# First-layer shift and scale modulation: packing the matmuls over PSUM column quadrants and folding the turn into a small summing matmul

A Trainium2 kernel in raw Bass, reviewed for correctness before it was run.

## The reference

~~~python
import jax, jax.numpy as jnp
from jax import lax
import numpy as np
D_MODEL = 1024
BATCH = 1
SEQ = 256
DEPTH = 1
DEC_BATCH = 1
DEC_SEQ = 32
PAST_LEN = 256
CHUNK = 64
EPS = 1e-6
D_POOL = D_MODEL // 2
POOL_WINDOWS = (2, 4, 8, 16)
POOL_GROUPS = len(POOL_WINDOWS)
POOL_GW = D_POOL // POOL_GROUPS
POOL_OUT_GW = D_MODEL // POOL_GROUPS
POOL_PAD = max(POOL_WINDOWS) - 1
D_CONV = D_MODEL // 2
CONV_WIDTH = 31
CONV_PAD = CONV_WIDTH - 1
N_EXPERTS = 32
TOP_K = 4
D_FF = D_MODEL
SWIGLU_LIMIT = 7.0
SWIGLU_ALPHA = 1.702
D_IN = D_POOL + 2 * D_CONV
kernel_name = "hybrid_pool_conformer_moe_stream_step"
def _rms_norm(x, g):
    xf = x.astype(jnp.float32)
    y = xf * lax.rsqrt(jnp.mean(xf * xf, axis=-1, keepdims=True) + EPS)
    return (y * g.astype(jnp.float32)).astype(x.dtype)
def _pool_mix(u, buf, pos0, pool_w, pool_scale):
    B, L, _ = u.shape
    full = jnp.concatenate([buf, u], axis=1)
    cs = jnp.cumsum(full.astype(jnp.float32), axis=1)
    cs = jnp.pad(cs, ((0, 0), (1, 0), (0, 0)))
    pos = pos0 + jnp.arange(L)
    outs = []
    for gi, w in enumerate(POOL_WINDOWS):
        seg = cs[:, :, gi * POOL_GW:(gi + 1) * POOL_GW]
        s = seg[:, POOL_PAD + 1:] - seg[:, POOL_PAD + 1 - w:POOL_PAD + 1 - w + L]
        cnt = jnp.minimum(pos + 1, w).astype(jnp.float32)
        mean = s / cnt[None, :, None]
        outs.append(mean - u[:, :, gi * POOL_GW:(gi + 1) * POOL_GW].astype(jnp.float32))
    pooled = jnp.stack(outs, axis=2).astype(u.dtype)
    y = jnp.einsum('blgc,gco->blgo', pooled, pool_w).reshape(B, L, D_MODEL)
    return y * pool_scale, full[:, -POOL_PAD:]
def _conv_mix(v, buf, conv_dw, conv_b, ln_g, ln_b, w_out_conv):
    a, g = v[..., :D_CONV], v[..., D_CONV:]
    u = a * jax.nn.sigmoid(g)
    full = jnp.concatenate([buf, u], axis=1)
    y = lax.conv_general_dilated(full, conv_dw[:, None, :], window_strides=(1,), padding='VALID',
                                 dimension_numbers=('NWC', 'WIO', 'NWC'),
                                 feature_group_count=D_CONV) + conv_b
    yf = y.astype(jnp.float32)
    mu = jnp.mean(yf, axis=-1, keepdims=True)
    var = jnp.mean(jnp.square(yf - mu), axis=-1, keepdims=True)
    yn = ((yf - mu) * lax.rsqrt(var + EPS) * ln_g + ln_b).astype(v.dtype)
    return jax.nn.silu(yn) @ w_out_conv, full[:, -CONV_PAD:]
def _moe(h, router_w, router_b, exp_w_gate, exp_b_gate, exp_w_up, exp_b_up, exp_w_down, exp_b_down):
    B, L, _ = h.shape
    t = h.reshape(B * L, D_MODEL)
    logits = (t @ router_w + router_b).astype(jnp.float32)
    top_vals, top_idx = lax.top_k(logits, TOP_K)
    top_w = jax.nn.softmax(top_vals, axis=-1)
    combine = jnp.sum(jax.nn.one_hot(top_idx, N_EXPERTS, dtype=jnp.float32) * top_w[..., None], axis=1)
    out = jnp.zeros((B * L, D_MODEL), jnp.float32)
    for e in range(N_EXPERTS):
        gt = jnp.minimum(t @ exp_w_gate[e] + exp_b_gate[e], SWIGLU_LIMIT)
        up = jnp.clip(t @ exp_w_up[e] + exp_b_up[e], -SWIGLU_LIMIT, SWIGLU_LIMIT)
        act = gt * jax.nn.sigmoid(SWIGLU_ALPHA * gt) * (up + 1.0)
        out = out + combine[:, e:e + 1] * (act @ exp_w_down[e] + exp_b_down[e]).astype(jnp.float32)
    return out.astype(h.dtype).reshape(B, L, D_MODEL)
def _layer(x, c, pool_buf, conv_buf, pos0, norm1_g, norm2_g, w_ada, b_ada, w_in, pool_w, pool_scale,
           conv_dw, conv_b, conv_ln_g, conv_ln_b, conv_w_out, gate_w, gate_b, w_out,
           router_w, router_b, exp_w_gate, exp_b_gate, exp_w_up, exp_b_up, exp_w_down, exp_b_down):
    B = x.shape[0]
    mod = (jax.nn.silu(c) @ w_ada + b_ada).reshape(B, 6, 1, D_MODEL)
    sh1, sc1, g1, sh2, sc2, g2 = mod[:, 0], mod[:, 1], mod[:, 2], mod[:, 3], mod[:, 4], mod[:, 5]
    h = _rms_norm(x, norm1_g) * (1.0 + sc1) + sh1
    proj = h @ w_in
    a, new_pool = _pool_mix(proj[..., :D_POOL], pool_buf, pos0, pool_w, pool_scale)
    b, new_conv = _conv_mix(proj[..., D_POOL:], conv_buf, conv_dw, conv_b, conv_ln_g, conv_ln_b, conv_w_out)
    gates = jax.nn.sigmoid(h @ gate_w + gate_b)
    merged = gates[..., :D_MODEL] * a + gates[..., D_MODEL:] * b
    x = x + g1 * (merged @ w_out)
    h2 = _rms_norm(x, norm2_g) * (1.0 + sc2) + sh2
    x = x + g2 * _moe(h2, router_w, router_b, exp_w_gate, exp_b_gate, exp_w_up, exp_b_up, exp_w_down, exp_b_down)
    return x, new_pool, new_conv
def setup_inputs(seed: int = 0) -> dict:
    key = jax.random.key(seed)
    ks = jax.random.split(key, 32)
    f32 = jnp.float32
    def nrm(k, shape, scale):
        return jax.random.normal(k, shape, f32) * scale
    D = D_MODEL
    return {
        "x_prompt": nrm(ks[0], (BATCH, SEQ, D), 1.0),
        "x_sample": nrm(ks[1], (DEC_BATCH, DEC_SEQ, D), 1.0),
        "state_pool": nrm(ks[2], (DEPTH, DEC_BATCH, POOL_PAD, D_POOL), 1.0),
        "state_conv": nrm(ks[3], (DEPTH, DEC_BATCH, CONV_PAD, D_CONV), 1.0),
        "c_prompt": nrm(ks[4], (BATCH, D), 1.0),
        "c_sample": nrm(ks[5], (DEC_BATCH, D), 1.0),
        "norm1_g": 1.0 + nrm(ks[6], (DEPTH, D), 0.02),
        "norm2_g": 1.0 + nrm(ks[7], (DEPTH, D), 0.02),
        "final_g": 1.0 + nrm(ks[8], (D,), 0.02),
        "w_ada": nrm(ks[9], (DEPTH, D, 6 * D), 0.3 * D ** -0.5),
        "b_ada": nrm(ks[10], (DEPTH, 6 * D), 0.02),
        "w_in": nrm(ks[11], (DEPTH, D, D_IN), D ** -0.5),
        "pool_w": nrm(ks[12], (DEPTH, POOL_GROUPS, POOL_GW, POOL_OUT_GW), POOL_GW ** -0.5),
        "pool_scale": 1.0 + nrm(ks[13], (DEPTH, D), 0.02),
        "conv_dw": nrm(ks[14], (DEPTH, CONV_WIDTH, D_CONV), CONV_WIDTH ** -0.5),
        "conv_b": nrm(ks[15], (DEPTH, D_CONV), 0.02),
        "conv_ln_g": 1.0 + nrm(ks[16], (DEPTH, D_CONV), 0.02),
        "conv_ln_b": nrm(ks[17], (DEPTH, D_CONV), 0.02),
        "conv_w_out": nrm(ks[18], (DEPTH, D_CONV, D), D_CONV ** -0.5),
        "gate_w": nrm(ks[19], (DEPTH, D, 2 * D), D ** -0.5),
        "gate_b": nrm(ks[20], (DEPTH, 2 * D), 0.02),
        "w_out": nrm(ks[21], (DEPTH, D, D), D ** -0.5),
        "router_w": nrm(ks[22], (DEPTH, D, N_EXPERTS), D ** -0.5),
        "router_b": nrm(ks[23], (DEPTH, N_EXPERTS), 0.01),
        "exp_w_gate": nrm(ks[24], (DEPTH, N_EXPERTS, D, D_FF), D ** -0.5),
        "exp_b_gate": nrm(ks[25], (DEPTH, N_EXPERTS, D_FF), 0.01),
        "exp_w_up": nrm(ks[26], (DEPTH, N_EXPERTS, D, D_FF), D ** -0.5),
        "exp_b_up": nrm(ks[27], (DEPTH, N_EXPERTS, D_FF), 0.01),
        "exp_w_down": nrm(ks[28], (DEPTH, N_EXPERTS, D_FF, D), D_FF ** -0.5),
        "exp_b_down": nrm(ks[29], (DEPTH, N_EXPERTS, D), 0.01),
    }
def reference(x_prompt, x_sample, state_pool, state_conv, c_prompt, c_sample,
              norm1_g, norm2_g, final_g, w_ada, b_ada, w_in, pool_w, pool_scale,
              conv_dw, conv_b, conv_ln_g, conv_ln_b, conv_w_out, gate_w, gate_b, w_out,
              router_w, router_b, exp_w_gate, exp_b_gate, exp_w_up, exp_b_up, exp_w_down, exp_b_down):
    xp, xs = x_prompt, x_sample
    Bp = x_prompt.shape[0]
    pool_p, conv_p, pool_s, conv_s = [], [], [], []
    for l in range(DEPTH):
        lp = (norm1_g[l], norm2_g[l], w_ada[l], b_ada[l], w_in[l], pool_w[l], pool_scale[l],
              conv_dw[l], conv_b[l], conv_ln_g[l], conv_ln_b[l], conv_w_out[l], gate_w[l], gate_b[l], w_out[l],
              router_w[l], router_b[l], exp_w_gate[l], exp_b_gate[l], exp_w_up[l], exp_b_up[l],
              exp_w_down[l], exp_b_down[l])
        zp = jnp.zeros((Bp, POOL_PAD, D_POOL), xp.dtype)
        zc = jnp.zeros((Bp, CONV_PAD, D_CONV), xp.dtype)
        xp, npp, ncp = _layer(xp, c_prompt, zp, zc, 0, *lp)
        xs, nps, ncs = _layer(xs, c_sample, state_pool[l], state_conv[l], PAST_LEN, *lp)
        pool_p.append(npp); conv_p.append(ncp); pool_s.append(nps); conv_s.append(ncs)
    y_prompt = _rms_norm(xp, final_g)
    y_sample = _rms_norm(xs, final_g)
    new_pool_prompt = jnp.stack(pool_p, axis=0)
    new_conv_prompt = jnp.stack(conv_p, axis=0)
    new_pool_sample = jnp.stack(pool_s, axis=0)
    new_conv_sample = jnp.stack(conv_s, axis=0)
    return (y_prompt, y_sample, new_pool_prompt, new_conv_prompt, new_pool_sample, new_conv_sample)
_drawn_inputs = setup_inputs
def setup_inputs(seed=0):
    import zlib
    import numpy as np
    out = dict(_drawn_inputs(seed))
    spreads = {}
    factors = {'state_pool': 3.946,
     'norm2_g': 4.665,
     'final_g': 8.887,
     'pool_scale': 7.116,
     'conv_b': 8.0,
     'conv_ln_g': 8.0,
     'conv_ln_b': 8.0,
     'gate_b': 8.0,
     'router_b': 4.356,
     'exp_b_gate': 31.609,
     'exp_b_up': 32.96,
     'exp_b_down': 64.0}
    for name, (base, spread) in spreads.items():
        noise = np.random.default_rng([zlib.crc32(name.encode()), seed]).standard_normal(out[name].shape)
        drawn = base * np.exp(spread * noise) if base else spread * noise
        out[name] = __import__('jax').numpy.asarray(drawn.astype(out[name].dtype))
    for name, factor in factors.items():
        out[name] = (out[name] * factor).astype(out[name].dtype)
    return out
~~~

## The kernel before

This version passed the check below.

Parts that the change does not touch are left out, as marked.

~~~python
from contextlib import ExitStack
import concourse.bass as bass
from concourse import mybir
F32 = mybir.dt.float32
I32 = mybir.dt.int32
ALU = mybir.AluOpType
ACT = mybir.ActivationFunctionType
AX = mybir.AxisListType.X
P = 128
D = 1024
KD = D // P
NP_TOK, NS_TOK = 256, 32
TOK = NP_TOK + NS_TOK
TT = 3
ROWS = [P, P, NS_TOK]
EPS = 1e-6
WINDOWS = (2, 4, 8, 16)
POOL_PAD = max(WINDOWS) - 1
WIDTH = 31
CONV_PAD = WIDTH - 1
DC = D // 2
CT = DC // P
E = 32
TOPK = 4
LIMIT = 7.0
FAR = 3.4028234e38
ALPHA = 1.702
SLOTS = 64
MAX_ITEMS_E = -(-TOK // SLOTS)
MAX_ITEMS = E + TOPK * TOK // SLOTS
N_TAB = MAX_ITEMS + 2
HALF = 512
PSEG = [(POOL_PAD, 0, NP_TOK), (2 * POOL_PAD + NP_TOK, NP_TOK, NS_TOK)]
CSEG = [(CONV_PAD, 0, NP_TOK), (2 * CONV_PAD + NP_TOK, NP_TOK, NS_TOK)]
PEXT = TOK + 2 * POOL_PAD
CEXT = TOK + 2 * CONV_PAD
CW = CEXT - CONV_PAD
RING = 12
SLOT = 2 * D
PIECES = 12
FRONT = ([("mod1", 0, i) for i in range(2)] + [("in", c, 0) for c in (4, 2)]
         + [("mod1", g, i) for g in range(1, 4) for i in range(2)] + [("in", c, 0) for c in (5, 3, 0, 1)]
         + [piece for c in range(8) for piece in (("gate", c, 0), ("ada", 1 + c // 4, 2 * c % 8), ("ada", 1 + c // 4, 2 * c % 8 + 1))]
         + [("pool", 0, 0)] + [("conv", h, 0) for h in range(2)] + [("out", q, h) for h in range(2) for q in range(2)])
N_FRONT = len(FRONT)
F_END = -(-N_FRONT // RING) * RING
USES = [len([f for f in range(N_FRONT) if f % RING == s]) for s in range(RING)]
CONV_SPLIT = 18
STATES_AT, MEAN_AT, VAR_AT = (1, 2), 5, 7
LAST_ORDER = (0, 2, 1)
OUT_ORDER = (0, 2, 1)
WO_BANK = ((4, 5), (7, 4), (6, 6))
H2T_BANK = ((0, 1), (0, 1), (2, 3))
C_N1, C_GB, C_PS, C_CB, C_LG, C_LB, N_COLS = 0, 8, 24, 32, 36, 40, 44
def build(nc, x_prompt, x_sample, state_pool, state_conv, c_prompt, c_sample, norm1_g, norm2_g, final_g,
          w_ada, b_ada, w_in, pool_w, pool_scale, conv_dw, conv_b, conv_ln_g, conv_ln_b, conv_w_out,
          gate_w, gate_b, w_out, router_w, router_b, exp_w_gate, exp_b_gate, exp_w_up, exp_b_up,
          exp_w_down, exp_b_down, y_prompt, y_sample, new_pool_p, new_conv_p, new_pool_s, new_conv_s):
    with ExitStack() as ctx:
        def sb(name, shape, dt=F32):
            return ctx.enter_context(nc.sbuf_tensor(name, shape, dt))
        def sem(name):
            return ctx.enter_context(nc.semaphore(name))
        ring = sb("ring", [P, RING, SLOT])
        x = sb("x", [P, TT, D])
        h2 = sb("h2", [P, TT, D])
        ident = sb("ident", [P, P])
        before = sb("before", [P, P])
        ones = sb("ones", [P, P])
        slot_no = sb("slot_no", [P, 2, SLOTS])
        ada_sel = sb("ada_sel", [12, 12, 32])
        bada = sb("bada", [12, HALF])
        n2rows = sb("n2rows", [64, HALF])
        stage = sb("stage", [N_COLS, P])
        c_stage = sb("c_stage", [2 * KD, P])
        c_cols = sb("c_cols", [P, 2 * KD])
        cols = sb("cols", [P, N_COLS])
        dwc = sb("dwc", [P, CT, 32])
        biases = sb("biases", [P, 2, D])
        rw = sb("rw", [P, KD, E])
        rb = sb("rb", [1, E])
        cT = sb("cT", [P, KD, 32])
        csig = sb("csig", [P, 16])
        shc = sb("shc", [P, 2 * KD])
        scc = sb("scc", [P, 2 * KD])
        invc = sb("invc", [P, CT, 16])
        stat = sb("stat", [P, 32])
        logit = sb("logit", [P, TT, E])
        rt = sb("rt", [P, 8, TT, E])
        top = sb("top", [P, TT, 8])
        routed = sb("routed", [P, 2, TT, E + 1])
        item_col = sb("item_col", [P, 2, TT])
        base = sb("base", [P, 2, E + 1])
        base_i = sb("base_i", [1, E + 1], I32)
        owner = rt[:, 3, :, :].rearrange("p t e -> p (t e)")[:, 0:N_TAB]
# ... lines 96 to 114 left out
        wsum = view(11640, 2, PEXT)
        rows = view(12276, 3, HALF)
        tmp = view(13812, CT, CW)
        act_c = view(9216, CT, TOK)
# ... lines 119 to 146 left out
        bank = [ctx.enter_context(nc.psum_tensor(f"bank{i}", [P, HALF], F32)) for i in range(8)]
# ... lines 148 to 266 left out
        mod_rows = nc.dram_tensor("mod_rows", (2, 2, 2 * D), F32, kind="Internal").ap()
# ... lines 268 to 276 left out
        wd_v = exp_w_down[0].rearrange("e (k p) n -> e p k n", p=P)
        def front_piece(f):
            kind, a, b = FRONT[f]
            slot = ring[:, f % RING, :]
# ... lines 281 to 291 left out
            return (wout_v[:, 4 * a:4 * a + 4, HALF * b:HALF * (b + 1)], slot.rearrange("p (k n) -> p k n", k=4))
        def front_ready(eng, f):
            eng.wait_ge(slot_ld[f % RING], 16 * (f // RING + 1))
        first_of = {}
        for f, (kind, a, b) in enumerate(FRONT):
            first_of.setdefault((kind, a), f)
        ada_piece = {(a, b): f for f, (kind, a, b) in enumerate(FRONT) if kind == "ada"}
        pool_stage = [biases[0:POOL_PAD, 0, 0:DC], biases[0:CONV_PAD, 0, DC:D]]
        dw_stage = biases[0:WIDTH, 1, 0:DC]
        out_stage = [biases[0:POOL_PAD, 1, DC:D], biases[0:POOL_PAD, 1, 0:DC],
                     biases[0:CONV_PAD, 0, DC:D], biases[0:CONV_PAD, 0, 0:DC]]
        def last_bank(t, hh):
            return bank[5][32 * hh:32 * hh + 32, :] if t == 2 else bank[(6, 3)[t] + hh][:, :]
        def turned(eng, i, t, half):
            eng.wait_ge(h2T_mm, 2 * i + 1 + half)
            r = ROWS[t]
            src = bank[H2T_BANK[t][half]][:, 0:4 * r].rearrange("p (k n) -> p k n", n=r)
            dst = h2T_s[:, 4 * half:4 * half + 4, :] if t == 2 else h2T[:, 4 * half:4 * half + 4, P * t:P * (t + 1)]
            if half == 0:
                nc.scalar.activation(dst, src, ACT.Copy).then_inc(h2T_ev[0], 1)
            else:
                nc.vector.tensor_copy(dst, src).then_inc(h2T_ev[1], 1)
        block = ctx.enter_context(nc.Block())
        @block.sync
        def _(sp):
            small = [(stage[at:at + k, :], src.rearrange("(k p) -> k p", p=P), cols_ld) for at, src, k in
                     ((C_N1, norm1_g[0], 8), (C_GB, gate_b[0], 16), (C_PS, pool_scale[0], 8), (C_CB, conv_b[0], 4),
                      (C_LG, conv_ln_g[0], 4), (C_LB, conv_ln_b[0], 4))]
            small += [(dw_stage, conv_dw[0], dw_ld), (pool_stage[0], state_pool[0, 0], st_ld),
                      (pool_stage[1], state_conv[0, 0], st_ld)]
            n2 = norm2_g[0].rearrange("(a j n) -> a j n", a=1, n=HALF)
            small += [(n2rows[32 * j + gg:32 * j + gg + 1, :], n2[:, j, :], n2_ld) for j in range(2) for gg in range(2)]
            small += [(rw[:, :, :], router_w[0].rearrange("(k p) e -> p k e", p=P), router_ld),
                      (rb[:, :], router_b[0:1, :], router_ld)]
# ... lines 326 to 328 left out
            for f in range(N_FRONT):
                if f >= RING:
                    sp.wait_ge(piece_used, f - RING + 1)
                src, dst = front_piece(f)
                sp.dma_start(dst, src).then_inc(slot_ld[f % RING], 16)
                for dst, src, done in small[3 * (f - 1):3 * f] if f else []:
                    sp.dma_start(dst, src).then_inc(done, 16)
            def expert(e, last_use):
                for i in range(PIECES):
                    sp.wait_ge(piece_used, last_use(i))
                    w = (wg_v, wu_v, wd_v)[i // 4]
                    sp.dma_start(ring[:, i, :].rearrange("p (k n) -> p k n", k=2),
                                 w[e][:, 2 * (i % 4):2 * (i % 4) + 2, :]).then_inc(slot_ld[i], 16)
            expert(0, lambda i: max(f for f in range(N_FRONT) if f % RING == i) + 1)
            sp.wait_ge(base_ready, 1)
            with sp.Fori(1, E) as e:
                at = sp.value_load(base_i[0:1, bass.ds(e, 1)], min_val=1, max_val=MAX_ITEMS)
                expert(e, lambda i: at * PIECES + (F_END - PIECES + i + 1))
            sp.dma_start(fgb, final_g.rearrange("(a d) -> a d", a=1).broadcast_to([P, D])).then_inc(fg_ld, 16)
            for i, t in enumerate(LAST_ORDER):
                sp.wait_ge(y_ready, i + 1)
                dst = y_sample[0] if t == 2 else y_prompt[0, P * t:P * (t + 1), :]
                sp.dma_start(dst, ybuf[0:ROWS[t], t, :]).then_inc(stored, 16)
            sp.wait_ge(stored, 16 * (4 + TT))
        @block.gpsimd
        def _(pool):
            g = nc.gpsimd
            n = [0]
            def step(ins):
                n[0] += 1
                ins.then_inc(chain_p, 1)
                pool.wait_ge(chain_p, n[0])
            step(g.memset(ident[:, :], 0.0))
            g.affine_select(out=ident[:, :], in_=ident[:, :], compare_op=ALU.not_equal, fill=1.0, base=0,
                            pattern=[[-1, P]], channel_multiplier=1).then_inc(const, 1)
            g.memset(ones[:, :], 1.0).then_inc(const, 1)
            g.memset(cT[:, :, :], 0.0).then_inc(const, 1)
            step(g.memset(ada_sel[:, :, :], 0.0))
            g.affine_select(out=ada_sel[:, :, :], in_=ada_sel[:, :, :], compare_op=ALU.not_equal, fill=1.0,
                            base=0, pattern=[[-1, 12], [0, 32]], channel_multiplier=1).then_inc(const, 1)
            g.memset(up_ext[:, :, 0:POOL_PAD], 0.0).then_inc(const, 1)
            step(g.memset(before[:, :], 1.0))
            g.affine_select(out=before[:, :], in_=before[:, :], compare_op=ALU.is_gt, fill=0.0, base=0,
                            pattern=[[1, P]], channel_multiplier=-1).then_inc(const, 1)
            step(g.iota(slot_i[:, :, :], pattern=[[0, 2], [1, SLOTS]], base=0, channel_multiplier=0))
            step(g.tensor_copy(slot_no[:, :, :], slot_i[:, :, :]))
            step(g.iota(part_i, pattern=[[0, SLOTS]], base=0, channel_multiplier=1))
            step(g.tensor_copy(part_no[:, :], part_i))
            for w in range(CT):
                step(g.tensor_scalar(invc[:, w, :], slot_no[:, 0, 0:16], 1.0, float(WINDOWS[w]), ALU.add, ALU.min))
            g.memset(dwc[:, :, :], 0.0).then_inc(const, 1)
            for w in range(CT):
                pool.wait_ge(pu_ready, w + 1)
                if w == 0:
                    pool.wait_ge(hist_ready, 1)
                    pool.wait_ge(mod_ready, 1)
                src = up_ext[:, w, :]
                for d in range(w + 1):
                    lo = (1 << (d + 1)) - 1
                    dst = wsum[:, d % 2, :]
                    step(g.tensor_tensor(dst[:, lo:], src[:, lo:], src[:, lo - (1 << d):PEXT - (1 << d)], ALU.add))
                    src = dst
# ... lines 391 to 414 left out
                for i in range(PIECES):
                    pool.wait_ge(slot_ld[i], (e + (USES[i] + 1)) * 16)
                    pool.sem_inc(weights_ready, 1)
        @block.scalar
        def _(act):
            a = nc.scalar
            for at, src in ((0, c_prompt[0]), (KD, c_sample[0])):
                act.dma_start(c_stage[at:at + KD, :], src.rearrange("(k p) -> k p", p=P)).then_inc(c_ld, 16)
            act.dma_start(bada[:, :], b_ada[0].rearrange("(k n) -> k n", n=HALF)).then_inc(ada_ld, 16)
            act.wait_ge(c_cols_ready, 1)
            a.activation(csig[:, :], c_cols[:, :], ACT.Sigmoid).then_inc(csig_ready, 1)
            act.wait_ge(zeroed, 1)
            act.wait_ge(x_ld, 32)
            for t in range(TT):
                r = ROWS[t]
                a.activation(view(2304 + D * t, D)[0:r, :], x[0:r, t, :], ACT.Square,
                             accum_out=stat[0:r, t:t + 1]).then_inc(ssq, 1)
            act.wait_ge(mean2, 1)
            a.activation(stat[:, 4:7], stat[:, 8:11], ACT.Sqrt).then_inc(sqrt_ready, 1)
            for g in range(4):
                act.wait_ge(ada_mm, g + 1)
                if g >= 2:
                    act.wait_ge(modT, g - 1)
                cs = slice(256 * (g % 2), 256 * (g % 2) + 256)
                a.activation(rows[0:64, 0, cs], bank[4][0:64, cs], ACT.Copy).then_inc(rows_ready, 1)
            act.wait_ge(stT, 1)
            act.wait_ge(xn_ready, 3)
            act.wait_ge(xT, KD)
            a.activation(up_ext[:, :, NP_TOK + POOL_PAD:NP_TOK + 2 * POOL_PAD],
                         bank[6][:, 0:CT * 32].rearrange("p (c n) -> p c n", n=32)[:, :, 0:POOL_PAD],
                         ACT.Copy).then_inc(hist_ready, 1)
            a.activation(uc_ext[:, :, NP_TOK + CONV_PAD:NP_TOK + 2 * CONV_PAD],
                         bank[6][:, 128:128 + CT * 32].rearrange("p (c n) -> p c n", n=32)[:, :, 0:CONV_PAD],
                         ACT.Copy).then_inc(hist_ready, 1)
            for n in range(12):
                if n in (0, 1, 4, 5):
                    c = n if n < 2 else n - 2
                    act.wait_ge(in_mm, n + 1)
                    ins = a.activation(sig_g[:, c, :], bank[n % 4][:, 0:TOK], ACT.Sigmoid)
                    ins.then_inc(sig_ready, 1)
                    act.wait_ge(sig_ready, c + 1)
                elif n >= 8:
                    act.wait_ge(in_mm, n + 1)
                    for c0, t0, m in PSEG:
                        ins = a.activation(up_ext[:, n - 8, c0:c0 + m], bank[n % 4][:, t0:t0 + m], ACT.Copy)
                    ins.then_inc(pu_ready, 1)
            for n in range(2 * KD):
                act.wait_ge(gate_mm, n + 1)
                a.activation(gates[:, n, :], bank[n % 4][:, 0:TOK], ACT.Sigmoid,
                             bias=cols[:, C_GB + n:C_GB + n + 1]).then_inc(gate_ev, 1)
                if n in STATES_AT:
                    for i in range(2 * (n - STATES_AT[0]), 2 * (n - STATES_AT[0]) + 2):
                        act.wait_ge(outT, i + 1)
                        a.activation(out_stage[i], bank[6 + i % 2][0:(POOL_PAD, CONV_PAD)[i // 2], :],
                                     ACT.Copy).then_inc(out_ev, 1)
                elif n == STATES_AT[1] + 1:
                    for i, dst in enumerate((new_pool_p, new_pool_s, new_conv_p, new_conv_s)):
                        act.wait_ge(out_ev, i + 1)
                        act.dma_start(dst[0, 0], out_stage[i]).then_inc(stored, 16)
                elif n == MEAN_AT:
                    act.wait_ge(mean_mm, 1)
                    act.wait_ge(u_ready, CT)
                    a.activation(ln_mean, bank[6][:, 0:CW], ACT.Copy, scale=1.0 / DC).then_inc(mean_ready, 1)
                    act.wait_ge(cen_ready, 1)
                    a.activation(tmp[:, :, :], yc[:, :, :], ACT.Square).then_inc(sq_ready, 1)
                elif n == 9:
                    act.wait_ge(ada_mm, 5)
                    a.activation(rows[:, 1, :], bank[4][:, :], ACT.Copy).then_inc(rows_ready, 1)
                    act.wait_ge(rows_ready, 5)
                    for j in range(4):
                        act.dma_start(mod_rows[0][:, HALF * j:HALF * (j + 1)], rows[32 * j:32 * j + 2, 1, :]) \
                            .then_inc(rows_out[0], 16)
                elif n == VAR_AT:
                    act.wait_ge(chain_a, 1)
                    a.activation(ln_mean, ln_var, ACT.Sqrt).then_inc(std_ready, 1)
                elif n == VAR_AT + 1:
                    act.wait_ge(yn_ready, 1)
                    for c in range(CT):
                        a.activation(tmp[:, c, :], yc[:, c, :], ACT.Sigmoid, scale=cols[:, C_LG + c:C_LG + c + 1],
                                     bias=cols[:, C_LB + c:C_LB + c + 1]).then_inc(zsig_ready, 1)
            act.wait_ge(ada_mm, 6)
            a.activation(rows[:, 2, :], bank[5][:, :], ACT.Copy).then_inc(rows_ready, 1)
            def spread(buf, b, at, done):
                for gg, r in ((0, P), (1, NS_TOK)):
                    act.dma_start(buf[0:r, gg, :], mod_rows[b][gg:gg + 1, D * at:D * (at + 1)].broadcast_to([r, D])) \
                        .then_inc(done, 16)
            act.wait_ge(rows_out[0], 64)
            spread(g1b, 0, 0, spread_ld[0])
            act.wait_ge(a2rows, 1)
            for j in range(4):
                act.dma_start(mod_rows[1][:, HALF * j:HALF * (j + 1)], rows[32 * j:32 * j + 2, 2, :]) \
                    .then_inc(rows_out[1], 16)
            act.wait_ge(merged_ready, KD)
# ... lines 508 to 532 left out
            act.wait_ge(ohwT_mm, 1)
            a.activation(ohwT, bank[1][:, 0:TT * P], ACT.Copy).then_inc(ohwT_ev, 1)
            act.wait_ge(xg_mm, 1)
            a.activation(xg, bank[0][:, :], ACT.Copy).then_inc(xg_ev, 1)
            act.wait_ge(xgT_mm, 1)
            a.activation(xgT, bank[1][:, :], ACT.Copy).then_inc(xgT_ev, 1)
            act.sem_inc(y_ev, 1)
            act.wait_ge(base_ready, 1)
            items = act.value_load(base_i[0:1, E:E + 1], min_val=E, max_val=MAX_ITEMS)
            with act.Fori(0, items) as n:
                act.wait_ge(gate_read, n + 2)
                a.activation(gsig, gmin, ACT.Sigmoid, scale=ALPHA).then_inc(gsig_ready, 1)
                act.wait_ge(xg_mm, n + 2)
                a.activation(xg, bank[0][:, :], ACT.Copy).then_inc(xg_ev, 1)
                act.wait_ge(xgT_mm, n + 2)
                a.activation(xgT, bank[1][:, :], ACT.Copy).then_inc(xgT_ev, 1)
                act.wait_ge(ohwT_mm, n + 2)
                a.activation(ohwT, bank[1][:, 0:TT * P], ACT.Copy).then_inc(ohwT_ev, 1)
                act.wait_ge(y_mm, n + 1)
                a.activation(ysb, bank[5][:, :], ACT.Copy).then_inc(y_ev, 1)
            for i, t in enumerate(LAST_ORDER):
                r = ROWS[t]
                for hh in range(2):
                    act.wait_ge(x3_ready, 2 * i + hh + 1)
                    a.activation(ring[0:r, t, HALF * hh:HALF * (hh + 1)], x[0:r, t, HALF * hh:HALF * (hh + 1)],
                                 ACT.Square, accum_out=stat[0:r, 18 + 3 * hh + t:19 + 3 * hh + t]).then_inc(ssq3, 1)
                act.wait_ge(mean2, 2 + TT + i)
                a.activation(stat[:, 4 + t:5 + t], stat[:, 8 + t:9 + t], ACT.Sqrt).then_inc(sqrt_ready, 1)
        @block.vector
        def _(dve):
# ... lines 563 to 573 left out
            step(v.memset(stat[:, :], 0.0))
            v.memset(n2rows[:, :], 0.0).then_inc(zeroed, 1)
            dve.wait_ge(cT1, 1)
            v.tensor_copy(c_cols[:, :], bank[5][:, 0:2 * KD]).then_inc(c_cols_ready, 1)
            dve.wait_ge(csig_ready, 1)
            dve.wait_ge(c_cols_ready, 1)
            dve.wait_ge(const, 3)
            v.tensor_tensor(cT[:, :, 0:2], c_cols[:, :].rearrange("p (g k) -> p k g", g=2),
                            csig[:, :].rearrange("p (g k) -> p k g", g=2), ALU.mult).then_inc(cT_ready, 1)
            dve.wait_ge(ssq, TT)
            rstd(stat[:, 0:3], 1)
            for t in range(TT):
                r = ROWS[t]
                v.tensor_scalar(h2[0:r, t, :], x[0:r, t, :], stat[0:r, 4 + t:5 + t], None, ALU.mult).then_inc(xn_ready, 1)
            for k in range(KD):
                dve.wait_ge(xT, k + 1)
                v.tensor_copy(hT[:, k, :], bank[k % 4][:, 0:TOK]).then_inc(xT_ev, 1)
            dve.wait_ge(colT, 1)
            v.tensor_copy(cols[:, :], bank[5][:, 0:N_COLS]).then_inc(cols_ready, 1)
            dve.wait_ge(cols_ready, 1)
            v.memset(uc_ext[:, :, 0:CONV_PAD], 0.0).then_inc(hist0_ready, 1)
            dve.wait_ge(const, 7)
            v.reciprocal(invc[:, :, :], invc[:, :, :]).then_inc(mod_ready, 1)
            dve.wait_ge(xT_ev, KD)
            for g in range(4):
                dve.wait_ge(modT, g + 1)
                modv = bank[7][:, 128 * (g % 2):128 * (g % 2) + 128].rearrange("p (k m) -> p k m", k=2)
                step(v.tensor_copy(shc[:, 4 * g:4 * g + 4].rearrange("p (k g) -> p k g", k=2), modv[:, :, 0:2]))
                for gg in range(2):
                    ins = v.scalar_tensor_tensor(out=scc[:, 4 * g:4 * g + 4].rearrange("p (k g) -> p g k", k=2)[:, gg, :],
                                                 in0=modv[:, :, 32 + gg], scalar=1.0, in1=cols[:, C_N1 + 2 * g:C_N1 + 2 * g + 2],
                                                 op0=ALU.add, op1=ALU.mult)
                    step(ins) if gg == 0 else ins.then_inc(mod_ready, 1)
                dve.wait_ge(mod_ready, 2 + g)
                for k in range(2 * g, 2 * g + 2):
                    for gg, (t0, m) in enumerate(((0, NP_TOK), (NP_TOK, NS_TOK))):
                        ins = v.tensor_scalar(hT[:, k, t0:t0 + m], hT[:, k, t0:t0 + m], scc[:, 2 * k + gg:2 * k + gg + 1],
                                              shc[:, 2 * k + gg:2 * k + gg + 1], ALU.mult, ALU.add)
                    ins.then_inc(hT_ready, 1)
            dve.wait_ge(dwT, 1)
            dve.wait_ge(const, 7)
            v.tensor_copy(dwc[:, :, 0:WIDTH], bank[5][:, 0:CT * 32].rearrange("p (c n) -> p c n", n=32)[:, :, 0:WIDTH]) \
                .then_inc(dw_ready, 1)
            dve.wait_ge(hist_ready, 2)
            dve.wait_ge(hist0_ready, 1)
            steps = [0]
            def glu(tiles):
                for c in tiles:
                    m_in = c + 2 if c < 2 else c + 4
                    dve.wait_ge(in_mm, m_in + 1)
                    dve.wait_ge(sig_ready, c + 1)
                    for c0, t0, m in CSEG:
                        ins = v.tensor_tensor(uc_ext[:, c, c0:c0 + m], bank[m_in % 4][:, t0:t0 + m],
                                              sig_g[:, c, t0:t0 + m], ALU.mult)
                    ins.then_inc(u_ready, 1)
            def conv(tiles, k0, k1):
                for k in range(k0, k1):
                    for c in tiles:
                        if k:
                            dve.wait_ge(conv_step, steps[0] - 1)
                        tap = dwc[:, c, k:k + 1]
                        if k == 0:
                            ins = v.tensor_scalar(yc[:, c, :], uc_ext[:, c, 0:CW], tap, cols[:, C_CB + c:C_CB + c + 1],
                                                  ALU.mult, ALU.add)
                        else:
                            ins = v.scalar_tensor_tensor(out=yc[:, c, :], in0=uc_ext[:, c, k:k + CW], scalar=tap,
                                                         in1=yc[:, c, :], op0=ALU.mult, op1=ALU.add)
# ... lines 641 to 663 left out
            for c in range(CT):
                ins = v.tensor_scalar(yc[:, c, :], yc[:, c, :], cols[:, C_LG + c:C_LG + c + 1],
                                      cols[:, C_LB + c:C_LB + c + 1], ALU.mult, ALU.add)
                step(ins)
            dve.wait_ge(pooled_ready, CT)
# ... lines 669 to 675 left out
            v.memset(h2[:, 2, :], 0.0).then_inc(h2_zero, 1)
            dve.wait_ge(rows_ready, 6)
            dve.wait_ge(n2_ld, 64)
            v.scalar_tensor_tensor(out=rows[0:64, 2, :], in0=rows[0:64, 2, :], scalar=1.0, in1=n2rows[:, :],
                                   op0=ALU.add, op1=ALU.mult).then_inc(a2rows, 1)
            dve.wait_ge(gate_ev, 2 * KD)
# ... lines 682 to 694 left out
            def add_output(t, hh, src, done):
                r, gg, cs = ROWS[t], t // 2, slice(HALF * hh, HALF * (hh + 1))
                part = view(13812 + HALF * hh, HALF)[0:r, :]
                v.tensor_tensor(part, src, g1b[0:r, gg, cs], ALU.mult).then_inc(wo_ev, 1)
                wo_reads[0] += 1
                dve.wait_ge(wo_ev, wo_reads[0])
                v.tensor_tensor(x[0:r, t, cs], x[0:r, t, cs], part, ALU.add).then_inc(done, 1)
            for i, t in enumerate(OUT_ORDER):
                r, gg = ROWS[t], t // 2
# ... lines 704 to 724 left out
                step(v.scalar_tensor_tensor(out=h2[0:r, t, :], in0=x[0:r, t, :], scalar=stat[0:r, 4 + t:5 + t],
                                            in1=a2b[0:r, gg, :], op0=ALU.mult, op1=ALU.mult))
                v.tensor_tensor(h2[0:r, t, :], h2[0:r, t, :], sh2b[0:r, gg, :], ALU.add).then_inc(h2_ready, 1)
                if i == 1:
                    dve.wait_ge(stored, 64)
# ... lines 730 to 744 left out
            step(ins)
            v.tensor_tensor(rt[:, 7, :, :], rt[:, 0, :, :], logit[:, :, :], ALU.not_equal).then_inc(sel_ready, 1)
            dve.wait_ge(sel_ready, 1)
            dve.wait_ge(exp_ready, 1)
# ... lines 749 to 852 left out
            def last_results(i, t):
                r = ROWS[t]
                dve.wait_ge(last_mm, i + 1)
                for hh in range(2):
                    cs = slice(HALF * hh, HALF * (hh + 1))
                    v.tensor_tensor(acc[0:r, t, cs], last_bank(t, hh), g2b[0:r, t // 2, cs], ALU.mult).then_inc(last_mul, 1)
                for hh in range(2):
                    cs = slice(HALF * hh, HALF * (hh + 1))
                    dve.wait_ge(last_mul, 2 * i + hh + 1)
                    v.tensor_tensor(x[0:r, t, cs], x[0:r, t, cs], acc[0:r, t, cs], ALU.add).then_inc(x3_ready, 1)
            def finish(i, t):
                r = ROWS[t]
# ... lines 865 to 879 left out
        def _(pe):
            mm, tr = nc.tensor.matmul, nc.tensor.transpose
            def keep_warm(count, out, src):
                for _ in range(count):
                    mm(out, ident[:, :], src, start=True, stop=True)
            pe.wait_ge(const, 4)
            pe.wait_ge(c_ld, 32)
            tr(bank[5][:, 0:2 * KD], c_stage[:, :], ident[0:2 * KD, 0:2 * KD]).then_inc(cT1, 1)
            def modulation(b, out, ks, used_before=0):
                for k in ks:
                    f = ada_piece[(b, k)]
                    front_ready(pe, f)
                    for j in range(4):
                        ins = mm(out[32 * j:32 * j + 32, :], cT[:, k, :], ring[:, f % RING, HALF * j:HALF * (j + 1)],
                                 start=(k == 0), stop=(k == KD - 1), skip_group_check=True)
                        if k == ks[0] and j == 0 and used_before:
                            ins.then_inc(piece_used, used_before)
                    ins.then_inc(ada_mm if k == KD - 1 else piece_used, 1)
                    if k == KD - 3:
                        for j in range(4):
                            mm(out[32 * j:32 * j + 32, :], ada_sel[:, 4 * b + j, :], bada[:, :], start=False, stop=False,
                               skip_group_check=True)
            pe.wait_ge(cT_ready, 1)
            pe.wait_ge(ada_ld, 16)
            def modulation1(g):
                cs = slice(256 * (g % 2), 256 * (g % 2) + 256)
                if g:
                    pe.wait_ge(rows_ready, g)
                for k in range(KD + 1):
                    for i in range(2):
                        f = FRONT.index(("mod1", g, i))
                        if k == 0:
                            front_ready(pe, f)
                        out = bank[4][32 * i:32 * i + 32, cs]
                        if k < KD:
                            ins = mm(out, cT[:, k, :], front_piece(f)[1][:, k, :], start=(k == 0), stop=False,
                                     skip_group_check=True)
                        else:
                            ins = mm(out, ada_sel[:, 2 * i + g // 2, :], bada[:, cs], start=False, stop=True,
                                     skip_group_check=True)
                ins.then_inc(ada_mm, 1)
            def turn_modulation1(g):
                pe.wait_ge(rows_ready, g + 1)
                if g:
                    pe.wait_ge(mod_ready, g + 1)
                for c in range(2):
                    at = 256 * (g % 2) + P * c
                    ins = tr(bank[7][:, 128 * (g % 2) + 64 * c:128 * (g % 2) + 64 * c + 64], rows[0:64, 0, at:at + P],
                             ident[0:64, 0:64])
                ins.then_inc(modT, 1)
            modulation1(0)
            pe.wait_ge(xn_ready, TT)
            for k in range(KD):
                if k >= 4:
                    pe.wait_ge(xT_ev, k - 3)
                for t in range(TT):
                    r = ROWS[t]
                    ins = tr(bank[k % 4][:, P * t:P * t + r], h2[0:r, t, P * k:P * (k + 1)], ident[0:r, 0:r])
                    if k == 0 and t == 0:
                        ins.then_inc(piece_used, 2)
                ins.then_inc(xT, 1)
            turn_modulation1(0)
            pe.wait_ge(c_cols_ready, 1)
            pe.wait_ge(cols_ld, 16 * 6)
            tr(bank[5][:, 0:N_COLS], stage[:, :], ident[0:N_COLS, 0:N_COLS]).then_inc(colT, 1)
            pe.wait_ge(xT_ev, KD)
            for g in range(4):
                for n in range(4):
                    f = first_of[("in", (4, 2)[n // 2])]
                    front_ready(pe, f)
                    for k in range(2 * g, 2 * g + 2):
                        pe.wait_ge(hT_ready, k + 1)
                        ins = mm(bank[n][:, 0:TOK], front_piece(f)[1][:, k, P * (n % 2):P * (n % 2 + 1)], hT[:, k, :],
                                 start=(k == 0), stop=(k == KD - 1))
                    if g == 3:
# ... lines 955 to 960 left out
            for c in range(CT):
                ins = tr(bank[5][:, 32 * c:32 * c + WIDTH], dw_stage[:, P * c:P * (c + 1)], ident[0:WIDTH, 0:WIDTH])
            ins.then_inc(dwT, 1)
            pe.wait_ge(st_ld, 32)
            for c in range(CT):
                tr(bank[6][:, 32 * c:32 * c + POOL_PAD], pool_stage[0][:, P * c:P * (c + 1)], ident[0:POOL_PAD, 0:POOL_PAD])
            for c in range(CT):
                ins = tr(bank[6][:, 128 + 32 * c:128 + 32 * c + CONV_PAD], pool_stage[1][:, P * c:P * (c + 1)],
                         ident[0:CONV_PAD, 0:CONV_PAD])
            ins.then_inc(stT, 1)
            for n in range(4, 12):
                f = first_of[("in", (4, 2, 5, 3, 0, 1)[n // 2])]
                w = front_piece(f)[1]
                front_ready(pe, f)
                m = n - 4
                if m in (0, 1, 4, 5):
                    pe.wait_ge(sig_ready, (m if m < 2 else m - 2) + 1)
                else:
                    pe.wait_ge(u_ready, (m - 2 if m < 4 else m - 4) + 1)
                for k in range(KD):
                    ins = mm(bank[n % 4][:, 0:TOK], w[:, k, P * (n % 2):P * (n % 2 + 1)], hT[:, k, :],
                             start=(k == 0), stop=(k == KD - 1))
                    if k == 0 and n % 2 == 0:
                        ins.then_inc(piece_used, 8 if n == 4 else 1)
                ins.then_inc(in_mm, 1)
            for n in range(2 * KD):
                f = first_of[("gate", n // 2)]
                w = front_piece(f)[1]
                front_ready(pe, f)
                if n < 4:
                    pe.wait_ge(pu_ready, n + 1)
                else:
                    pe.wait_ge(gate_ev, n - 3)
                for k in range(KD):
                    ins = mm(bank[n % 4][:, 0:TOK], w[:, k, P * (n % 2):P * (n % 2 + 1)], hT[:, k, :],
                             start=(k == 0), stop=(k == KD - 1))
                    if k == 0 and n in (0, 8):
# ... lines 998 to 1030 left out
            for m in range(KD):
# ... lines 1032 to 1036 left out
                mm(bank[m % 4][:, 0:TOK], w[:, m // 2, P * (m % 2):P * (m % 2 + 1)], pooled[:, m // 2, :],
                   start=True, stop=True).then_inc(pm_mm, 1)
            pe.wait_ge(act_c_ready, 1)
            for m in range(KD):
# ... lines 1041 to 1068 left out
            def turn(i, t):
                r = ROWS[t]
                pe.wait_ge(h2_ready, i + 1)
                for half in range(2):
# ... lines 1073 to 1079 left out
                    ins.then_inc(h2T_mm, 1)
            pe.wait_ge(rows_ready, 6)
            out_half(0, 0, 1)
            out_half(0, 1, 0)
# ... lines 1084 to 1227 left out
_INS = ["x_prompt", "x_sample", "state_pool", "state_conv", "c_prompt", "c_sample", "norm1_g", "norm2_g", "final_g",
# ... lines 1229 to 1231 left out
_OUTS = [(1, 256, 1024), (1, 32, 1024), (1, 1, 15, 512), (1, 1, 30, 512), (1, 1, 15, 512), (1, 1, 30, 512)]
def kernel(**inputs):
# ... lines 1234 to 1239 left out
    for name in _INS:
        a = _np.ascontiguousarray(inputs[name])
        arrays[f"in_{name}"] = a
        args.append(nc.dram_tensor(f"in_{name}", a.shape, _mybir.dt.from_np(a.dtype), kind="ExternalInput").ap())
    for i, shape in enumerate(_OUTS):
        args.append(nc.dram_tensor(f"out_{i}", shape, _mybir.dt.float32, kind="ExternalOutput").ap())
# ... lines 1246 to 1249 left out
~~~

## The change

The four first-norm modulation steps used two 32-partition column tiles with 256-column outputs and a separate matmul per shift and scale chunk. The new version streams shift and scale together as one 512-column moving operand and spreads the eight contraction tiles over all four 32-partition quadrants of bank 4, two per quadrant. A constant `tile_sum` matrix then adds the four partial sums and turns rows into columns in one matmul per 128 columns. Only eight columns of bank 7 are left for VectorE to read.

~~~diff
--- before.py
+++ after.py
@@ -67,8 +67,9 @@
         ident = sb("ident", [P, P])
         before = sb("before", [P, P])
         ones = sb("ones", [P, P])
         slot_no = sb("slot_no", [P, 2, SLOTS])
+        tile_sum = sb("tile_sum", [P, 2])
         ada_sel = sb("ada_sel", [12, 12, 32])
         bada = sb("bada", [12, HALF])
         n2rows = sb("n2rows", [64, HALF])
         stage = sb("stage", [N_COLS, P])
@@ -365,8 +366,13 @@
             g.memset(cT[:, :, :], 0.0).then_inc(const, 1)
             step(g.memset(ada_sel[:, :, :], 0.0))
             g.affine_select(out=ada_sel[:, :, :], in_=ada_sel[:, :, :], compare_op=ALU.not_equal, fill=1.0,
                             base=0, pattern=[[-1, 12], [0, 32]], channel_multiplier=1).then_inc(const, 1)
+            step(g.memset(tile_sum[:, :], 0.0))
+            for j in range(4):
+                ins = g.affine_select(out=tile_sum[:, :], in_=tile_sum[:, :], compare_op=ALU.not_equal, fill=1.0,
+                                      base=-32 * j, pattern=[[-1, 2]], channel_multiplier=1)
+                step(ins) if j < 3 else ins.then_inc(const, 1)
             g.memset(up_ext[:, :, 0:POOL_PAD], 0.0).then_inc(const, 1)
             step(g.memset(before[:, :], 1.0))
             g.affine_select(out=before[:, :], in_=before[:, :], compare_op=ALU.is_gt, fill=0.0, base=0,
                             pattern=[[1, P]], channel_multiplier=-1).then_inc(const, 1)
@@ -432,12 +438,11 @@
             act.wait_ge(mean2, 1)
             a.activation(stat[:, 4:7], stat[:, 8:11], ACT.Sqrt).then_inc(sqrt_ready, 1)
             for g in range(4):
                 act.wait_ge(ada_mm, g + 1)
-                if g >= 2:
-                    act.wait_ge(modT, g - 1)
-                cs = slice(256 * (g % 2), 256 * (g % 2) + 256)
-                a.activation(rows[0:64, 0, cs], bank[4][0:64, cs], ACT.Copy).then_inc(rows_ready, 1)
+                if g:
+                    act.wait_ge(modT, g)
+                a.activation(rows[:, 0, :], bank[4][:, :], ACT.Copy).then_inc(rows_ready, 1)
             act.wait_ge(stT, 1)
             act.wait_ge(xn_ready, 3)
             act.wait_ge(xT, KD)
             a.activation(up_ext[:, :, NP_TOK + POOL_PAD:NP_TOK + 2 * POOL_PAD],
@@ -591,18 +596,17 @@
             dve.wait_ge(colT, 1)
             v.tensor_copy(cols[:, :], bank[5][:, 0:N_COLS]).then_inc(cols_ready, 1)
             dve.wait_ge(cols_ready, 1)
             v.memset(uc_ext[:, :, 0:CONV_PAD], 0.0).then_inc(hist0_ready, 1)
-            dve.wait_ge(const, 7)
+            dve.wait_ge(const, 8)
             v.reciprocal(invc[:, :, :], invc[:, :, :]).then_inc(mod_ready, 1)
             dve.wait_ge(xT_ev, KD)
             for g in range(4):
                 dve.wait_ge(modT, g + 1)
-                modv = bank[7][:, 128 * (g % 2):128 * (g % 2) + 128].rearrange("p (k m) -> p k m", k=2)
-                step(v.tensor_copy(shc[:, 4 * g:4 * g + 4].rearrange("p (k g) -> p k g", k=2), modv[:, :, 0:2]))
+                step(v.tensor_copy(shc[:, 4 * g:4 * g + 4], bank[7][:, 0:4]))
                 for gg in range(2):
                     ins = v.scalar_tensor_tensor(out=scc[:, 4 * g:4 * g + 4].rearrange("p (k g) -> p g k", k=2)[:, gg, :],
-                                                 in0=modv[:, :, 32 + gg], scalar=1.0, in1=cols[:, C_N1 + 2 * g:C_N1 + 2 * g + 2],
+                                                 in0=bank[7][:, 4:8].rearrange("p (k g) -> p g k", k=2)[:, gg, :], scalar=1.0, in1=cols[:, C_N1 + 2 * g:C_N1 + 2 * g + 2],
                                                  op0=ALU.add, op1=ALU.mult)
                     step(ins) if gg == 0 else ins.then_inc(mod_ready, 1)
                 dve.wait_ge(mod_ready, 2 + g)
                 for k in range(2 * g, 2 * g + 2):
@@ -610,9 +614,9 @@
                         ins = v.tensor_scalar(hT[:, k, t0:t0 + m], hT[:, k, t0:t0 + m], scc[:, 2 * k + gg:2 * k + gg + 1],
                                               shc[:, 2 * k + gg:2 * k + gg + 1], ALU.mult, ALU.add)
                     ins.then_inc(hT_ready, 1)
             dve.wait_ge(dwT, 1)
-            dve.wait_ge(const, 7)
+            dve.wait_ge(const, 8)
             v.tensor_copy(dwc[:, :, 0:WIDTH], bank[5][:, 0:CT * 32].rearrange("p (c n) -> p c n", n=32)[:, :, 0:WIDTH]) \
                 .then_inc(dw_ready, 1)
             dve.wait_ge(hist_ready, 2)
             dve.wait_ge(hist0_ready, 1)
@@ -901,33 +905,31 @@
                                skip_group_check=True)
             pe.wait_ge(cT_ready, 1)
             pe.wait_ge(ada_ld, 16)
             def modulation1(g):
-                cs = slice(256 * (g % 2), 256 * (g % 2) + 256)
                 if g:
                     pe.wait_ge(rows_ready, g)
-                for k in range(KD + 1):
-                    for i in range(2):
-                        f = FRONT.index(("mod1", g, i))
-                        if k == 0:
-                            front_ready(pe, f)
-                        out = bank[4][32 * i:32 * i + 32, cs]
-                        if k < KD:
-                            ins = mm(out, cT[:, k, :], front_piece(f)[1][:, k, :], start=(k == 0), stop=False,
-                                     skip_group_check=True)
-                        else:
-                            ins = mm(out, ada_sel[:, 2 * i + g // 2, :], bada[:, cs], start=False, stop=True,
-                                     skip_group_check=True)
+                s0 = FRONT.index(("mod1", g, 0))
+                front_ready(pe, s0)
+                front_ready(pe, s0 + 1)
+                for k in range(KD):
+                    q = k % 4
+                    ins = mm(bank[4][32 * q:32 * q + 32, :], cT[:, k, :], ring[:, s0:s0 + 2, 256 * k:256 * k + 256],
+                             start=(k < 4), stop=(k >= 5), skip_group_check=True)
+                    if k == 3:
+                        for i in range(2):
+                            mm(bank[4][0:32, 256 * i:256 * i + 256], ada_sel[:, 2 * i + g // 2, :],
+                               bada[:, 256 * (g % 2):256 * (g % 2) + 256], start=False, stop=True, skip_group_check=True)
                 ins.then_inc(ada_mm, 1)
             def turn_modulation1(g):
                 pe.wait_ge(rows_ready, g + 1)
                 if g:
                     pe.wait_ge(mod_ready, g + 1)
-                for c in range(2):
-                    at = 256 * (g % 2) + P * c
-                    ins = tr(bank[7][:, 128 * (g % 2) + 64 * c:128 * (g % 2) + 64 * c + 64], rows[0:64, 0, at:at + P],
-                             ident[0:64, 0:64])
+                for i in range(4):
+                    ins = mm(bank[7][:, 2 * i:2 * i + 2], rows[:, 0, P * i:P * (i + 1)], tile_sum[:, :],
+                             start=True, stop=True)
                 ins.then_inc(modT, 1)
+            pe.wait_ge(const, 5)
             modulation1(0)
             pe.wait_ge(xn_ready, TT)
             for k in range(KD):
                 if k >= 4:
~~~

## The check

The check is the build for the chip, then a run in the instruction-level simulator with its race detector on. The run must end, and the outputs must be finite and agree with the reference within bounds. The ways it can end:

A. it passes
B. a data race: two accesses to the same memory (SBUF, PSUM or DRAM) that nothing orders, a PSUM bank conflict among them
C. a semaphore race: a wait that different increments can meet, or an increment or clear that is not ordered with a wait and can change what the wait sees
D. deadlock or hang: instructions wait on each other for ever, whether the build finds the cycle, the simulator stops, or the run times out
E. NaN or inf turns up in an output or on the way
F. wrong values: finite, but they differ from the reference by more than the check allows
G. a read of memory that was never written or still holds another tile's data, or an access out of bounds
H. the build refuses the kernel: no space, an operand or instruction that the hardware rules do not allow, or a check of the builder such as low-precision accumulation
I. the chip stops the program with an error

## The review, before the run

**Accumulation in bank 4.** `start=(k < 4)` gives each quadrant q = k % 4 its own first matmul over all 512 columns. By the Trainium skill's PSUM page, a first matmul clears bits per bank and quadrant, so the four groups do not disturb one another. Tiles k = 4..7 then add, and `modulation` already uses four quadrants of one bank this way.

The bias goes only to `bank[4][0:32, ...]` after k = 3. Quadrant 0's bits are set there by k = 0, so it adds once and k = 4 adds after it.

The flags are untidy. Bias has `stop=True`, yet k = 4 follows with `stop=False`, because `stop=(k >= 5)`. Quadrant 0's last write is therefore not marked last. The same page says the last-matmul flag has no effect on accumulation, and every one of these matmuls has `skip_group_check=True`. This is finite and correct unless the simulator's group check ignores that argument.

**Operand shape.** The moving operand `ring[:, s0:s0 + 2, 256 * k:256 * k + 256]` is [128, 2, 256] and the output is [32, 512]. Both have 512 free elements and the output fits one bank. The builder must compare sizes rather than dimensions. The mod1 pieces sit at FRONT positions (0,1), (4,5), (6,7), (8,9), all below RING = 12, so s0 is also the slot number. Both `front_ready` calls precede the reads.

**Layout.** Rows columns 0..255 hold shift and 256..511 hold scale. The turn computes out[m, n] = sum over q of rows[32q + n, 128i + m], with n the stream. Bank 7 columns 0..3 are shift as (k, g) and 4..7 are scale as (k, g). That matches the contiguous `shc` copy and the `"p (k g) -> p g k"` view for `scc`. The bias row `2 * i + g // 2` and its 256-column half are unchanged.

**tile_sum.** The select fills 1 where p = 32j + column, for j = 0..3. Each in-place pass but the last is chained by `step`, and the last increments `const`. The bias also lands in rows 2..31, but `tile_sum` never selects them.

**const counts.** The order is now ident 1, ones 2, cT 3, ada_sel 4, tile_sum 5, up_ext 6, before 7, dwc 8. PE waits 4 and then 5, and DVE waits 3 and then 8. GpSimd's read of the zeroed `up_ext` is covered through `mod_ready` 1, which follows `const` 8. PE's later use of `before` is covered through `mod_ready` as well, even if an unseen wait kept its old number.

**rows reuse.** The copy for step g now overwrites the whole row, and `if g: act.wait_ge(modT, g)` holds it until turn g-1 has read it. All 128 partitions of bank 4 are written before the copy, so there is no uninitialised read. The columns of `rows` are the same as before; only partitions 64..127 are added.

**Bank 4 reuse.** `pe.wait_ge(rows_ready, g)` holds `modulation1(g)` until copy g-1 is done. Turn 3 waits for `rows_ready` 4, so the later modulation in this bank is ordered too.

**Bank 7 reuse.** All steps share columns 0..7. Turn g waits for `mod_ready` g + 1, reached only after both scale operations of step g-1, so DVE has finished reading.

**Deadlock.** Copy g needs turn g-1, which needs copy g-1 and DVE step g-2. Turn 0 precedes the loop, so a cycle would need `modulation1(3)` ahead of turn 1 in the unseen lines. DVE's wait for `const` 8 depends only on GpSimd's start-up, which waits on nothing but its own chain.

**Completion and ring.** `ins` at the end is k = 7, and PE matmuls complete in program order, so `ada_mm` covers the bias and earlier quadrants. `piece_used` increments are untouched.

**Space.** `tile_sum` adds 8 bytes per partition. The visible tensors plus the known extent of the views come near 204 KiB of about 208 KiB, so the margin is small but probably sufficient.

Numerics change only in fp32 summing order. The least trusted place is the quadrant 0 flag sequence together with the [2, 256] moving operand.

A 0.82, B 0.03, C 0.02, D 0.02, E 0.01, F 0.03, G 0.02, H 0.04, I 0.01

Forecast: A.

## The result

The version passed the check.

## Which parts matter

Each of these was run through the same check:

- the change without its part at lines 369 to 369 (from `g.memset(up_ext[:, :, 0:POOL_PAD], 0.0).then_inc(const, 1)`) of the kernel before: read memory that it had not written, or went out of bounds ("RuntimeError: Attempt to read data for sbuf tensor tile_sum (id: 13) accessed memory that's uninitialized")
- the change without its part at lines 436 to 595 (from `if g >= 2:`) of the kernel before: read memory that it had not written, or went out of bounds ("RuntimeError: Attempt to read data for sbuf tensor arena (id: 42) accessed memory that's partially uninitialized")
- the change without its part at lines 905 to 930 (from `cs = slice(256 * (g % 2), 256 * (g % 2) + 256)`) of the kernel before: read memory that it had not written, or went out of bounds ("RuntimeError: Attempt to read data for psum tensor bank4 (id: 5) accessed memory that's partially uninitialized")

## Why

The change holds because every new reader has a new writer of the same size, the waits on the path, among them the tightened `modT` wait, cover the wider buffers, and the renumbered `const` wait still covers the `invc` writes. The check passed as a whole. The three runs with a part left out show writer and reader depending on each other; they do not test the waits one by one.

**The summing constant.** GpSimd zeroes `tile_sum` and sets a 1 at p = 32j + column for j = 0..3. The last select raises `const` to 5, and `pe.wait_ge(const, 5)` stands before `modulation1(0)`. Without the GpSimd part, the next increment (the `up_ext` memset) becomes the fifth, so this wait can still be met. The run then stopped on `tile_sum` as uninitialized.

**Renumbered `const`.** The `dwc` memset is now increment 8. The `invc` writes stand before it and after increment 7, so the first DVE wait had to become 8. Left at 7, nothing on that wait orders the reciprocal after the `invc` writes; this was not run on its own. The left-out part at lines 436 to 595 includes that wait, but its run stopped on the arena and does not decide the point. The second DVE wait follows the first on the same engine, so a 7 there would have done no harm (not run).

**Bank 4 and `rows`.** Quadrant q takes k = q with `start=(k < 4)` and then k = q + 4, over 512 columns. All 128 partitions of the bank are therefore written before `a.activation(rows[:, 0, :], bank[4][:, :], ACT.Copy)`. With the old TensorE code kept, step 0 writes 64 partitions and 256 columns, and the run stopped on `bank4` as partially uninitialized. With the old ScalarE copy kept, the new turn reads `rows` beyond what was copied, and the run stopped on the arena. `start=(k == 0)` would have left quadrants 1 to 3 without a first matmul (not run).

**Values.** The bias enters quadrant 0 only, after k = 0 has set its bits, so the sum over quadrants counts it once. In all four quadrants it would have counted four times (not run). Streams sit in rows 32q and 32q + 1, which `tile_sum` selects. Bank 7 columns 0..3 are shift and 4..7 scale, each as (k, g), which is what the DVE reads assume. The four `start=True` matmuls there clear bits, not data, and none accumulates.

**Reuse.** `modulation1(g)` waits for `rows_ready` g, so copy g-1 has left bank 4. Copy g waits for `modT` g, so turn g-1 has read `rows`. For g = 1 TensorE order already implies this: the code prints turn 0 before any place where `modulation1(1)` can stand. For g = 2 and 3 the explicit wait makes it independent of the omitted lines. Bank 7 lost its two halves, but turn g already waited for `mod_ready` g + 1. The reciprocal gives one count and each DVE step one more, so that value means step g-1 has finished reading.

**Not settled.** No run removes a single wait, changes the `stop` flags, or keeps only the old DVE reads of bank 7.

## On a chip

The Trainium skill's PSUM page supports the layout on trn2: written bits are cleared per bank and quadrant, and different column tiles may write the same bank at the same time. Nothing shown runs this kernel on a chip, so timing there is not known, and the ordering under real engine speeds rests on the semaphores and each engine's program order in the code.

## The review in hindsight

The forecast was right. The deciding step was setting the new footprint of each writer against its reader: "All 128 partitions of bank 4 are written before the copy, so there is no uninitialised read." Two of the runs with a part left out fail on exactly that match. The `const` recount (tile_sum 5, dwc 8) was another sound step, and the remaining run shows what the `tile_sum` writer is for.

One argument is missing. The turn issues four `start=True` matmuls into columns of one bank 7, and the review never says why that is safe. They are single matmuls with nothing accumulated later, and a start clears bits rather than data.

The place named as least trusted, the `stop` flags with the [2, 256] operand, gave no trouble: the build and the run accepted both.

## What to carry to other kernels

When a change widens what is read from PSUM or SBUF, set the partitions and columns written against those read at each hop, as the runs with one hop left out failed on unwritten bytes. When a counted start-up semaphore gains an increment in the middle, recount every wait after it; a wait left at its old count can be met one increment early, while the constant it should guard is unwritten. When matmuls are spread over quadrants of one bank, give each quadrant its own first matmul, and where the quadrants hold partial sums that are added later, check that any bias is counted once in that sum.
